# A change to a kernel

A Trainium2 kernel in Tile. Each change is traced through the code before it is run; then its result is given, and at the end why.

## The inputs

From the reference program:

~~~python
D_MODEL = 1024
BATCH = 1
SEQ = 256
DEPTH = 2
DEC_BATCH = 1
DEC_SEQ = 1024
PAST_LEN = 256
GRID_W = 64
HEAD_DIM = 64
CHUNK = 128
A_WIDTH = D_MODEL // 2
A_GROUPS = 4
A_GROUP_CH = A_WIDTH // A_GROUPS
B_HEADS = (D_MODEL // 2) // HEAD_DIM
B_KV_HEADS = B_HEADS // 4
C_HEADS = D_MODEL // HEAD_DIM
NA_MAX_ROWS = 8
NA_COLS = 16
D_FF = ((8 * D_MODEL // 3 + 255) // 256) * 256
ROPE_BASE = 10000.0
EPS = 1e-6
Q_BLOCK = 128
N_EVEN = (DEPTH + 1) // 2
N_ODD = DEPTH // 2
EVEN_SPLITS = (A_WIDTH, 2 * A_WIDTH, 2 * A_WIDTH + B_HEADS * HEAD_DIM, 2 * A_WIDTH + (B_HEADS + B_KV_HEADS) * HEAD_DIM)
EVEN_IN = 2 * A_WIDTH + (B_HEADS + 2 * B_KV_HEADS) * HEAD_DIM
ODD_IN = 3 * C_HEADS * HEAD_DIM
NEG = -1e30
kernel_name = 'hybrid_gmlp_gqa_natten_prefix_dit_step'
_drawn_inputs = setup_inputs
def setup_inputs(seed: int = 0) -> dict:
    key = jax.random.key(seed)
    ks = iter(jax.random.split(key, 32))
    def nrm(shape, scale):
        return jax.random.normal(next(ks), shape, jnp.float32) * scale
    def gain(shape):
        return 1.0 + nrm(shape, 0.01)
    d = D_MODEL
    return {
        'x_prompt': nrm((BATCH, SEQ, d), 1.0),
        'x_sample': nrm((DEC_BATCH, DEC_SEQ, d), 1.0),
        'cache_attn_k': nrm((DEC_BATCH, N_EVEN, PAST_LEN, B_KV_HEADS, HEAD_DIM), 1.0),
        'cache_attn_v': nrm((DEC_BATCH, N_EVEN, PAST_LEN, B_KV_HEADS, HEAD_DIM), 1.0),
        'cache_na_k': nrm((DEC_BATCH, N_ODD, PAST_LEN, C_HEADS, HEAD_DIM), 1.0),
        'cache_na_v': nrm((DEC_BATCH, N_ODD, PAST_LEN, C_HEADS, HEAD_DIM), 1.0),
        'c': nrm((DEC_BATCH, d), 1.0),
        'c_ctx': nrm((d,), 1.0),
        'mod_w': nrm((DEPTH, d, 6 * d), 0.5 * d ** -0.5),
        'mod_b': nrm((DEPTH, 6 * d), 0.01),
        'norm_mix_pre': gain((DEPTH, d)),
        'norm_mix_post': gain((DEPTH, d)),
        'norm_ffn_pre': gain((DEPTH, d)),
        'norm_ffn_post': gain((DEPTH, d)),
        'even_w_in': nrm((N_EVEN, d, EVEN_IN), d ** -0.5),
        'even_w_out': nrm((N_EVEN, d, d), d ** -0.5),
        'sgu_w': nrm((N_EVEN, A_GROUPS, CHUNK, CHUNK), CHUNK ** -0.5),
        'sgu_b': gain((N_EVEN, A_GROUPS, CHUNK)),
        'sgu_norm': gain((N_EVEN, A_WIDTH)),
        'q_norm': gain((N_EVEN, HEAD_DIM)),
        'k_norm': gain((N_EVEN, HEAD_DIM)),
        'odd_w_in': nrm((N_ODD, d, ODD_IN), d ** -0.5),
        'odd_w_out': nrm((N_ODD, d, d), d ** -0.5),
        'na_rpb': nrm((N_ODD, C_HEADS, 2 * NA_MAX_ROWS - 1, 2 * NA_COLS - 1), 0.02),
        'ffn_w_in': nrm((DEPTH, d, 2 * D_FF), d ** -0.5),
        'ffn_w_out': nrm((DEPTH, D_FF, d), D_FF ** -0.5),
    }
def setup_inputs(seed=0):
    import zlib
    import numpy as np
    out = dict(_drawn_inputs(seed))
    spreads = {}
    factors = {'cache_attn_k': 8.0,
     'cache_attn_v': 8.0,
     'norm_mix_pre': 5.597,
     'norm_mix_post': 8.0,
     'norm_ffn_pre': 8.0,
     'norm_ffn_post': 8.0,
     'sgu_b': 8.0,
     'sgu_norm': 8.0,
     'q_norm': 8.0,
     'k_norm': 5.868,
     'na_rpb': 196.133,
     'cache_na_k': 8.0,
     'cache_na_v': 8.0}
    for name, (base, spread) in spreads.items():
        noise = np.random.default_rng([zlib.crc32(name.encode()), seed]).standard_normal(out[name].shape)
        drawn = base * np.exp(spread * noise) if base else spread * noise
        out[name] = __import__('jax').numpy.asarray(drawn.astype(out[name].dtype))
    for name, factor in factors.items():
        out[name] = (out[name] * factor).astype(out[name].dtype)
    return out
~~~

## The kernel

This version passes the check below. Parts that the changes do not touch are left out, as marked.

~~~python
import itertools
from contextlib import ExitStack
import numpy as np
import concourse.bass as bass
import concourse.tile as tile
from concourse import mybir
from concourse._compat import with_exitstack
from concourse.masks import make_identity
F32 = mybir.dt.float32
F32R = mybir.dt.float32r
BF16 = mybir.dt.bfloat16
AF = mybir.ActivationFunctionType
ALU = mybir.AluOpType
AX = mybir.AxisListType
P = 128
D = 1024
KT = D // P
# ... lines 18 to 37 left out
def trunk_kernel(ctx: ExitStack, tc: tile.TileContext, A: dict, O: dict):
    nc = tc.nc
    PE, ACT, DVE, POOL, SP = nc.tensor, nc.scalar, nc.vector, nc.gpsimd, nc.sync
    sb = ctx.enter_context(tc.tile_pool(name="sb", bufs=1))
    ps = ctx.enter_context(tc.tile_pool(name="ps", bufs=1, space=bass.MemoryType.PSUM))
    dr = ctx.enter_context(tc.tile_pool(name="dr", bufs=1, space=bass.MemoryType.DRAM))
    count = [0]
    def name(s):
        count[0] += 1
        return f"{s}_{count[0]}"
    def tile_of(tag, bufs, slot):
        def make(shape, dt=F32):
            size = int(np.prod(shape[1:])) * (2 if dt == BF16 else 4)
            assert size <= slot, (tag, shape)
            return sb.tile(list(shape), dt, tag=tag, bufs=bufs, name=name(tag))
        return make
    wt = tile_of("w", 8, 4096)
    raw = tile_of("raw", 3, 4096)
    s5 = tile_of("s5", 17, 5120)
    t2 = tile_of("t2", 5, 2048)
    def sm(n):
        return sb.tile([P, n], F32, tag=f"sm{n}", bufs=12 if n == 1 else 4, name=name("sm"))
    def bank(shape=(P, 512)):
        return ps.tile(list(shape), F32, tag="B", bufs=3, name=name("B"))
    def bank_c(shape=(P, 512)):
        return ps.tile(list(shape), F32, tag="C", bufs=1, name=name("C"))
    def bank2(shape=(P, 1024)):
        return ps.tile(list(shape), F32, tag="A", bufs=2, name=name("A"))
# ... lines 66 to 110 left out
    def at_each(items, events):
        return [(start + at, lambda fn=fn, item=item: fn(item)) for start, item in items for at, fn in events]
    def weave(timeline, until=1000.0):
        in_order = [fn for _, fn in sorted([*timeline, (until, None)], key=lambda e: e[0])]
# ... lines 115 to 119 left out
    def pipeline(items, *stages):
        items = list(items)
        for step in range(len(items) + max(lag for lag, _ in stages)):
# ... lines 123 to 130 left out
        (eng or DVE).tensor_tensor(lo, src, f32(hi), op=ALU.subtract)
    def wload(i, make=None, eng=None, land=None):
        r = (land or raw)([P, 1024])
        SP.dma_start(r, A["wall"][i])
        make = make or wt
        h, l = make([P, 1024], F32R), make([P, 1024], F32R)
        split(h, l, r, eng or POOL)
        return h, l
    def mm3_steps(out, terms, per=1000):
        n = len(terms)
        for i, (sh, sl, mh, ml) in enumerate(terms):
# ... lines 142 to 146 left out
    def mm3(out, terms):
        for _ in mm3_steps(out, terms):
            pass
    def rstd_of(ss, n, scale, eps=EPS):
        v, r = sm(n), sm(n)
        DVE.tensor_scalar(v, ss, scale, eps, op0=ALU.mult, op1=ALU.add)
        POOL.tensor_tensor(r, v, mhalf[:, 0:n], op=ALU.pow)
        return r
    def finish(gen):
        for _ in gen:
            pass
    def filler(gen):
        def fill(n):
            for _ in range(n):
                next(gen, None)
        return fill
    def mod_load(l, part, k, make):
        r = make([P, D])
        SP.dma_start(r, A["mod_w"][l, rows(k), part * D : (part + 1) * D])
        return r
    def mod_put(l, w, what, res):
        tr = bank_c((P, 4, 64))
        for b in range(4):
            PE.transpose(tr[:, b, :], res[:, b * P : (b + 1) * P], ident[0:64, 0:64])
        tv = tr.rearrange("p b (j r) -> p b j r", j=2)
        for r in range(2):
# ... lines 173 to 176 left out
            else:
                gg = gpre[:, l, w, :].rearrange("p (j b) -> p j b", b=4)
                DVE.scalar_tensor_tensor(dst, src, 1.0, gg, op0=ALU.add, op1=ALU.mult)
    def first_mods():
        parts = [(part, k) for part in range(2) for k in range(KT)]
        there = {item: mod_load(0, *item, wt) for item in parts[:KT]}
        acc, res = {}, {}
        for part, k in parts:
            if k == 0:
                acc[part] = [bank((64, 512)) for _ in range(2)]
# ... lines 187 to 191 left out
            if part == 0:
                there[1, k] = mod_load(0, 1, k, wt)
            yield
            if k == KT - 1:
                for j in range(2):
                    h = slice(32 * j, 32 * j + 32)
                    DVE.tensor_tensor(res[part][h], acc[part][j][h], res[part][h], op=ALU.add)
                mod_put(0, 0, part, res[part])
                yield
    def mod_steps(l, part):
        total = [s5([P, D]) for _ in range(2)]
# ... lines 203 to 206 left out
        for k in range(KT):
# ... lines 208 to 211 left out
            for c in range(2):
                if k == 0:
                    DVE.tensor_scalar(total[c], r, cond[:, k, c : c + 1], None, op0=ALU.mult)
                else:
                    DVE.scalar_tensor_tensor(total[c], r, cond[:, k, c : c + 1], total[c], op0=ALU.mult, op1=ALU.add)
# ... lines 217 to 219 left out
        acc = bank_c()
# ... lines 221 to 223 left out
        DVE.tensor_tensor(res, acc[0:64], res, op=ALU.add)
# ... lines 225 to 234 left out
    def sumsq(src, n=D):
        junk, ss = t2([P, n], BF16), sm(1)
# ... lines 237 to 243 left out
    def prenorm_cols(t, xh, l, w, wide, lo=None):
        if wide:
            tr = bank2((P, KT, P))
            trs = [tr[:, k, :] for k in range(KT)]
        else:
            trs = []
            for _ in range(2):
                tr = bank((P, 4, P))
                trs += [tr[:, k, :] for k in range(4)]
# ... lines 253 to 269 left out
    def postnorm(y, xt, gate, dst):
        rs = rstd_of(sumsq(y), 1, 1.0 / D)
        nx = s5([P, D])
        DVE.scalar_tensor_tensor(nx, y, rs, gate, op0=ALU.mult, op1=ALU.mult)
        DVE.tensor_tensor(nx, nx, xt, op=ALU.add)
        SP.dma_start(dst, nx)
        return nx
    ORDER = (2, 3, 4, 5, 6, 7, 8, 9, 0, 1)
# ... lines 278 to 284 left out
        DVE.tensor_tensor(kl[a], src, h, op=ALU.subtract)
        ACT.copy(kh[o], src)
        DVE.tensor_tensor(kl[o], src, h, op=ALU.subtract)
    def put_o(o, dst, base):
        a, other = halves(base)
        ACT.copy(dst, o[other, :])
        DVE.tensor_tensor(dst, o[a, :], dst, op=ALU.add)
    class Job:
        def pair(self):
            th = wt([P, 2, 512], F32R)
            return th[:, 0], th[:, 1]
        def turn(self, i):
            if i >= len(self.groups):
                return
            tr, at = bank(), 0
            for _, qs in self.groups[i][1]:
                for a, col in qs:
                    PE.transpose(tr[:, at : at + P], self.p[a][:, col : col + P], ident)
                    at += P
            self.t[i] = tr, at
        def hi(self, i):
            if i >= len(self.groups):
                return
            tr, n = self.t[i]
            th, tl = self.pair()
            self.t[i] = tr, n, th, tl
            ACT.copy(th[:, 0:n], tr[:, 0:n])
        def lo(self, i):
            if i >= len(self.groups):
                return
            tr, n, th, tl = self.t[i]
            DVE.tensor_tensor(tl[:, 0:n], tr[:, 0:n], f32(th[:, 0:n]), op=ALU.subtract)
        def values(self, i):
# ... lines 318 to 320 left out
            if out not in self.o:
                self.o[out] = bank((P, 256))
# ... lines 323 to 326 left out
            _, _, th, tl = self.t.pop(i)
            at = 0
            for kt, qs in entries:
                n, o0 = P * len(qs), qs[0][0] * P
                for part in (th, tl):
                    self.left[out] -= 1
                    PE.matmul(self.o[out][:, o0 : o0 + n], self.value(kt), part[:, at : at + n], start=first, stop=self.left[out] == 0)
                    first = False
                at += n
    def run_jobs(jobs, slots, depth, extra, engines):
        live, n, more = {}, 0, True
        with tc.manual_schedule(engines=engines):
            while more or live:
# ... lines 340 to 343 left out
                for i in range(slots):
# ... lines 345 to 349 left out
                    for _, fn in sorted(now, key=lambda e: e[0]):
# ... lines 351 to 355 left out
    st = {}
# ... lines 357 to 363 left out
    with tc.manual_schedule(engines=every):
        front_load(ORDER[0])
        steps = first_mods()
        for _ in range(2):
            next(steps)
        front_rows(ORDER[0])
        for _ in range(10):
            next(steps)
        kv_raw = [s5([P, 1024]) for _ in range(2)]
        for i in range(2):
            SP.dma_start(kv_raw[i], A["wall"][U_KV + i])
        st["tr", ORDER[0]] = tr = bank2((P, KT, P))
        for k in range(KT):
            PE.transpose(tr[:, k, :], st["xh", ORDER[0]][:, k, :], ident)
        for _ in range(5):
            next(steps)
# ... lines 380 to 384 left out
    front_load(ORDER[1])
    early_tiles = ORDER[:1]
    q_raw = [s5([P, 1024]) for _ in range(4)]
# ... lines 388 to 396 left out
    def head_squares(n, src, nh, tmp):
        sq, ss = tmp[:, 0, 0 : nh * 64], sm(nh)
        ACT.activation(sq, src, AF.Square, bias=zerob)
        DVE.tensor_reduce(ss, sq.rearrange("p (h d) -> p h d", d=64), axis=AX.X, op=ALU.add)
        st[n] = src, nh, tmp, ss
    def head_rstd(n):
        src, nh, tmp, ss = st[n]
        st[n] = src, nh, tmp, rstd_of(ss, nh, 1.0 / 64)
    def head_scale(n, what):
        src, nh, tmp, rs = st[n]
        q3 = tmp[:, 1, 0 : nh * 64].rearrange("p (h d) -> p h d", d=64)
        DVE.tensor_tensor(q3, src.rearrange("p (h d) -> p h d", d=64), rs[:, :, None].to_broadcast([P, nh, 64]), op=ALU.mult)
        DVE.tensor_tensor(q3, q3, gains[:, None, what].to_broadcast([P, nh, 64]), op=ALU.mult)
    def head_turn(n, t):
        _, nh, tmp, _ = st[n]
        if t < 2:
            return
        sq, qn = tmp[:, 0, 0 : nh * 64], tmp[:, 1, 0 : nh * 64]
        q3 = qn.rearrange("p (h d) -> p h d", d=64)
        qv = qn.rearrange("p (h a b c) -> p h a b c", a=2, b=2, c=16)
        ov = sq.rearrange("p (h a b c) -> p h a b c", a=2, b=2, c=16)
        sv = rope[:, 1, t - 2, :].rearrange("p (a b c) -> p a b c", a=2, b=2)
        for b in range(2):
            DVE.tensor_tensor(ov[:, :, :, b, :], qv[:, :, :, 1 - b, :], sv[:, None, :, b, :].to_broadcast([P, nh, 2, 16]), op=ALU.mult)
        POOL.tensor_tensor(q3, q3, rope[:, 0, t - 2, None, :].to_broadcast([P, nh, 64]), op=ALU.mult)
    def head_sum(n, t):
        _, nh, tmp, _ = st[n]
        if t > 1:
            DVE.tensor_tensor(tmp[:, 1, 0 : nh * 64], tmp[:, 1, 0 : nh * 64], tmp[:, 0, 0 : nh * 64], op=ALU.add)
    def in_proj_rows(acc, t, units, nk, n):
        terms = []
        for k in range(KT):
            h, l = units[k // nk]
            c = slice((k % nk) * n, (k % nk + 1) * n)
            terms.append((hh[:, k, rows(t)], hl[:, k, rows(t)], h[:, c], l[:, c]))
        mm3(acc, terms)
    kh0 = [s5([P, 1280], F32R) for _ in range(2)]
    kl0 = [s5([P, 1280], F32R) for _ in range(2)]
    v0 = [s5([P, 10, P], F32R) for _ in range(2)]
    kvp = s5([P, 2, 2, 256], F32R)
    def front_square(t):
        if t not in early_tiles:
            st["xh", t], st["ss", t] = s5([P, KT, P]), sm(1)
            ACT.activation(st["xh", t].rearrange("p k f -> p (k f)"), st["x", t], AF.Square, bias=zerob, accum_out=st["ss", t])
    def front_rstd(t):
        if t not in early_tiles:
            st["rs", t] = rstd_of(st.pop(("ss", t)), 1, 1.0 / D)
    def front_hat(t):
        if t not in early_tiles:
            xh = st["xh", t].rearrange("p k f -> p (k f)")
            DVE.tensor_scalar(xh, st.pop(("x", t)), st.pop(("rs", t)), None, op0=ALU.mult)
    def front_turn(t):
        if t in early_tiles:
            return
        st["tr", t] = tr = bank2((P, KT, P))
        for k in range(KT):
            PE.transpose(tr[:, k, :], st["xh", t][:, k, :], ident)
    def front_mod(t, half):
        xh, tr, m = st["xh", t], st["tr", t], mods[:, 0, 0, 0 if t < 2 else 1]
        for k in range(4 * half, 4 * half + 4):
            ACT.activation(xh[:, k, :], tr[:, k, :], AF.Identity, bias=m[:, 1, k : k + 1], scale=m[:, 0, k : k + 1])
    def front_hi(t):
        DVE.tensor_copy(hh[:, :, rows(t)], st["xh", t])
    def front_lo(t):
        POOL.tensor_tensor(hl[:, :, rows(t)], st.pop(("xh", t)), f32(hh[:, :, rows(t)]), op=ALU.subtract)
    def front_kv(t):
        st["kv", t] = acc = bank((P, 256))
        in_proj_rows(acc, t, kv_units, 4, 256)
    def front_q(t):
        st["q", t] = acc = bank()
        in_proj_rows(acc, t, q_units, 2, 512)
    def kv_squares(t):
        head_squares(("k", t), st["kv", t][:, 0:P], 2, t2([P, 2, P]))
    def kv_values(t):
        acc = st["kv", t]
        vt = acc[:, P:].rearrange("p (g d) -> p g d", g=2)
        if t < 2:
            v32 = t2([P, P])
            DVE.tensor_copy(v32, acc[:, P:])
            SP.dma_start(O["attn_v"][rows(t), :], v32)
        for g in range(2):
            vd = vp[:, g, t, :] if t < 2 else v0[g][:, t - 2, :]
            split(vd[:, 0:64], vd[:, 64:128], vt[:, g, :])
    def front_keys(t):
# ... lines 481 to 487 stand in the diff
        for g in range(2):
            src = tr[64 * g : 64 * g + 64, :]
            if t < 2:
                put_k(kvp[:, g, 0, rows(t)], kvp[:, g, 1, rows(t)], src, 64 * g)
            else:
                put_k(kh0[g][:, rows(t - 2)], kl0[g][:, rows(t - 2)], src, 64 * g)
    def q_squares(t):
        head_squares(("qn", t), st.pop(("q", t)), 8, (raw if t < 2 else s5)([P, 2, 512]))
    def front_queries(t):
        qr = st.pop(("qn", t))[2][:, 1, :]
        st["qt", t] = tr = bank((P, 4, P))
        for j in range(4):
            PE.transpose(tr[:, j, :], qr[:, rows(j)], ident)
    def q_store(t):
        qt = t2([P, 4, P])
        ACT.copy(qt, st.pop(("qt", t)))
        SP.dma_start(q_d[:, :, rows(t)].rearrange("k p t -> p k t"), qt)
    for i in range(4):
        q_units.append((wt([P, 1024], F32R), wt([P, 1024], F32R)))
        split(*q_units[i], q_raw[i], DVE if i % 2 else POOL)
    def cache_steps():
        kv = raw([P, 2, 384])
        for g in range(2):
            SP.dma_start(kv[:, g, 0:256], A["ck0"][g])
            SP.dma_start(kv[:, g, 256:].rearrange("p (t d) -> p t d", d=64), A["cv0"][g])
        yield
        for g in range(2):
            split(kh0[g][:, 1024:], kl0[g][:, 1024:], kv[:, g, 0:256], POOL)
# ... lines 516 to 523 stand in the diff
        def steps():
            for g in range(2):
                d4 = q[g].rearrange("p (j b) c -> p j b c", b=2)
                for b in range(2):
                    a, o = halves(64 * b)
                    ACT.copy(d4[a, :, b], src[g][a])
                    POOL.tensor_tensor(d4[o, :, b], src[g][a], f32(d4[a, :, b]), op=ALU.subtract)
                    yield
        return q, steps()
# ... lines 533 to 539 stand in the diff
        r = mod_load(l, part, 0, raw)
        yield
        acc = bank2()
        for k in range(KT):
            for j in range(2):
                PE.matmul(acc[0:32, 512 * j : 512 * j + 512], cond32[:, k], r[:, 512 * j : 512 * j + 512], start=k == 0, stop=k == KT - 1)
            if k < KT - 1:
                r = mod_load(l, part, k + 1, raw)
                yield
        bias = raw([32, 2, 512])
        for j in range(2):
            SP.dma_start(bias[:, j], A["mod_b"][l, part, 32 * j : 32 * j + 32])
        yield
# ... lines 553 to 570 stand in the diff
            self.q, self.g, self.store_to = q[h // 4][:, h % 4], h // 4, store
            self.p, self.t, self.o, self.left = [None, None], {}, {}, {}
            self.s, self.sm = [None, None], sm(12)
            self.groups = [(0, [(kt, [(0, kt * P), (1, kt * P)]) for kt in (2 * i, 2 * i + 1)]) for i in range(5)]
        def value(self, kt):
            return v0[self.g][:, kt, :]
        def scores(self, a):
            kh, kl = kh0[self.g], kl0[self.g]
            self.s[a] = bank2()
            for c in range(2):
                qs, cc = self.q[:, rows(a)], slice(c * 512, c * 512 + 512)
                PE.matmul(self.s[a][:, cc], qs, kh[:, cc], start=True, stop=False)
                PE.matmul(self.s[a][:, cc], qs, kl[:, cc], start=False, stop=True)
        def cached_scores(self):
            kh, kl = kh0[self.g], kl0[self.g]
            self.x = bank_c((P, 2, 256))
            for a in range(2):
                PE.matmul(self.x[:, a, :], self.q[:, rows(a)], kh[:, 1024:], start=True, stop=False)
                PE.matmul(self.x[:, a, :], self.q[:, rows(a)], kl[:, 1024:], start=False, stop=True)
        def maxima(self, a):
            m = self.sm[:, 0:4].rearrange("p (a c) -> p a c", c=2)
            if a == 2:
                DVE.tensor_reduce(m[:, :, 1], self.x, axis=AX.X, op=ALU.max, negate=True)
            else:
# ... lines 595 to 601 stand in the diff
            src, dst = (self.x[:, a, :], self.p[a][:, 1024:]) if c else (self.s[a], self.p[a][:, 0:1024])
            z = 4 + 2 * a + c
# ... lines 604 to 610 stand in the diff
        def store(self):
            self.store_to(self.o.pop(0))
        events = table(
            [(0.5, "scores", 0), (1.1, "maxima", 0), (1.5, "cached_scores"), (2.1, "maxima", 2), (2.34, "bias", 0)],
            [(2.5, "scores", 1), (3.44, "maxima", 1), (4.16, "exp", 0, 0), (4.36, "exp", 0, 1), (4.86, "scale", 0)],
            [(4.98, "bias", 1), (5.38, "exp", 1, 1), (7.01, "exp", 1, 0), (7.68, "scale", 1)],
            [(at, "turn", i) for i, at in enumerate((10.1, 10.69, 12.1, 12.11, 12.68))],
            [(at, "hi", i) for i, at in enumerate((10.37, 11.13, 12.37, 13.37, 14.37))],
            [(at, "lo", i) for i, at in enumerate((10.43, 11.43, 12.43, 13.43, 15.21))],
            [(at, "values", i) for i, at in enumerate((12.69, 14.3, 14.69, 15.69, 16.74))], [(17.17, "store")],
        )
    class Prompt(Job):
        def __init__(self, heads, store):
            n = len(heads)
            self.heads, self.store_to = heads, store
            self.p, self.t, self.o, self.left = [None, None], {}, {}, {}
            self.s, self.sm = {}, sm(24)
            self.groups = [(i, [((i, kt), [(0, i * 256 + kt * P), (1, i * 256 + kt * P)]) for kt in range(2)]) for i in range(n)]
        def value(self, at):
            return self.heads[at[0]][2](at[1])
        def scores(self, i):
            if i >= len(self.heads):
                return
            if i % 2 == 0:
                self.s[i // 2] = bank2((P, 2, 2, 256))
            q, keys, _ = self.heads[i]
            for a in range(2):
                s = self.s[i // 2][:, i % 2, a, :]
                PE.matmul(s, q(a), keys(0), start=True, stop=False)
                PE.matmul(s, q(a), keys(1), start=False, stop=True)
        def maxima(self, i):
            if i < len(self.heads):
                DVE.tensor_reduce(self.sm[:, 2 * i : 2 * i + 2], self.s[i // 2][:, i % 2], axis=AX.X, op=ALU.max, negate=True)
        def exps(self, i):
            if i >= len(self.heads):
                return
            for a in range(2):
                if i == 0:
                    self.p[a] = s5([P, 256 * len(self.heads)])
                ACT.activation(
                    self.p[a][:, 256 * i : 256 * i + 256], self.s[i // 2][:, i % 2, a, :], AF.Exp,
                    bias=self.sm[:, 2 * i + a : 2 * i + a + 1], accum_out=self.sm[:, 8 + 4 * a + i : 9 + 4 * a + i],
                )
        def scale(self, a):
            n = len(self.heads)
            z, p = self.sm[:, 16 + 4 * a : 16 + 4 * a + n], self.p[a].rearrange("p (h k) -> p h k", k=256)
            DVE.reciprocal(z, self.sm[:, 8 + 4 * a : 8 + 4 * a + n])
            POOL.tensor_tensor(p, p, z[:, :, None].to_broadcast([P, n, 256]), op=ALU.mult)
        def store(self, i):
            if i < len(self.heads):
                self.store_to(self.o.pop(i), i)
    def small_pair(_):
        return t2([P, 512], F32R), t2([P, 512], F32R)
    class Prompt0(Prompt):
        pair = small_pair
        events = [
            (0.643, "scores", 0), (1.643, "scores", 1), (2.016, "maxima", 0), (2.643, "scores", 2), (2.887, "exps", 0),
            (3.016, "maxima", 1), (3.643, "scores", 3), (4.016, "maxima", 2), (4.613, "maxima", 3), (4.999, "exps", 1),
            (5.442, "exps", 2), (6.276, "exps", 3), (6.859, "scale", 0), (7.919, "scale", 1), (10.037, "turn", 0),
            (10.2, "hi", 0), (10.3, "lo", 0), (11.037, "turn", 1), (11.2, "hi", 1), (11.3, "lo", 1), (12.037, "turn", 2),
            (12.2, "hi", 2), (12.3, "lo", 2), (12.6, "values", 0), (13.037, "turn", 3), (13.044, "store", 0), (13.2, "hi", 3),
            (13.3, "lo", 3), (13.448, "values", 1), (14.044, "store", 1), (14.297, "values", 2), (15.044, "store", 2),
            (15.179, "values", 3), (16.044, "store", 3),
        ]
    todo = [(iq, h) for iq in range(4) for h in range(8)] + [(4, 0), (4, 4)]
    osts, parts = {}, iter(())
    def latent_job(n):
        nonlocal parts
        if n >= len(todo):
            return None
        iq, h = todo[n]
        if h == 0:
            osts[iq] = raw([P, 4, 256])
        if iq < 4 and h == 3:
            qs[iq + 1], parts = query_load(qpairs[iq + 1])
        q, ost, t0 = qs[iq], osts[iq], qpairs[iq][0] * P
        def store(o, i=0):
            base = 64 * ((h + i) % 2)
            put_o(o, ost[base : base + 64, (h + i) // 2, :], base)
            if h + i == 7:
# ... lines 691 to 694 left out
        head = (lambda i: (lambda a: q[g][:, i, rows(a)], lambda part: kvp[:, g, part], lambda kt: vp[:, g, kt, :]))
# ... lines 696 to 699 left out
    def late_split(i, eng):
        v_units[i] = wt([P, 1024], F32R), wt([P, 1024], F32R)
        split(*v_units[i], st.pop(("vu", i)), eng)
    def first_gate_v(t, acc):
        st["acc", t] = acc
        terms = []
        for k in range(KT):
# ... lines 707 to 710 left out
            for i, (a, b) in enumerate(((hh, h), (hh, l), (hl, h))):
                PE.matmul(acc, a[:, k, rows(t)], b[:, c], start=k + i == 0, stop=k == KT - 1 and i == 2)
    gate_gens = {}
    def late_gate(i):
        if i not in gate_gens:
            gate_gens[i] = first_gate_v(ORDER[i], bank2()[:, 0:512] if i else bank_c())
        next(gate_gens[i], None)
    def latent_extra(n, i):
        return [(i + 0.95, lambda: next(parts, None))] + [(i + at, lambda: rest.pop(0)()) for at in (0.3, 0.6, 0.93)][: len(rest)] + [
# ... lines 720 to 743 left out
    def gelu_inner(item):
        tmp = st["tmp", item]
        DVE.tensor_scalar(tmp, tmp, 0.044715, 1.0, op0=ALU.mult, op1=ALU.add)
# ... lines 747 to 749 left out
    def gelu_outer(item):
        acc = st.pop(("acc", item))
        st["ge", item] = ge = t2(acc.shape)
        DVE.scalar_tensor_tensor(ge, st["tmp", item], 1.0, acc, op0=ALU.add, op1=ALU.mult)
    def gate_v(t):
        if t in ORDER[2:]:
            st["acc", t] = acc = bank()
            in_proj_rows(acc, t, v_units, 2, 512)
    def v_stats(t):
        stats, mv = sm(6), sm(2)
# ... lines 760 to 773 left out
    def u_split(g):
        make = wt if g else s5
        u_units[g] = make([P, 1024], F32R), make([P, 1024], F32R)
        split(*u_units[g], st.pop(("u", g)), POOL)
    def gate_u(item):
        (c0, n), g = item
        uh, ul = u_units[g]
        st["acc", item] = acc = bank((P, n))
# ... lines 782 to 789 left out
    def mix_bias(item):
        (c0, n), g = item
        tmp, mix = st["tmp", item], st.pop(("mix", item))
        DVE.tensor_tensor(
            tmp.rearrange("p (t q) -> p t q", q=P), mix.rearrange("p (t q) -> p t q", q=P),
            sgun[:, 1, g * P : g * P + P][:, None, :].to_broadcast([P, n // P, P]), op=ALU.add,
# ... lines 796 to 805 left out
    def o_split(i):
        make = s5 if i < 4 else wt
        early_w[i] = make([P, 1024], F32R), make([P, 1024], F32R)
        split(*early_w[i], st.pop(("ow", i)), DVE if i in (3, 5, 6, 7) else POOL)
    u_items, at = [], 10.0
# ... lines 811 to 815 left out
    weave([
        *at_each(enumerate(ORDER), [
# ... lines 818 to 820 left out
        *at_each(u_items, [
# ... lines 822 to 824 left out
        *at_each([(6.374, 0), (7.213, 3), (7.397, 1), (7.806, 2)], [(0.0, u_load)]),
        *at_each([(6.794, 0), (8.864, 1), (9.292, 2), (10.287, 3)], [(0.0, u_split)]),
        *[(0.408 + 0.9 * i, lambda: next(mod_part, None)) for i in range(21)],
        *at_each([(11.273, 4), (12.956, 0), (13.628, 1), (17.123, 2), (17.532, 5), (18.49, 3), (18.961, 6), (22.872, 7)], [(0.0, o_load)]),
        *at_each([(11.751, 4), (13.177, 0), (14.701, 1), (17.77, 2), (18.789, 3), (19.594, 5), (19.616, 6), (29.901, 7)], [(0.0, o_split)]),
    ])
    finish(mod_part)
    def out_proj(l, w, xsrc, dst, early=None):
# ... lines 833 to 845 left out
        def product(t):
# ... lines 847 to 857 left out
            if early:
                DVE.tensor_tensor(y[:, 0:512], y[:, 0:512], early[t], op=ALU.add)
# ... lines 860 to 864 left out
        pipeline(ORDER, (0, load), (1, product), (3 if early else 2, lambda t: t in ORDER[-DEFER:] or cols(t)), (1, norms))
        return [lambda t=t: cols(t) for t in ORDER[-DEFER:]]
    def ffn(l, ubase, xsrc, dst, extra, before, after=()):
        y = {t: s5([P, D]) for t in ORDER}
# ... lines 869 to 890 left out
        def output(item):
# ... lines 892 to 894 left out
            for i in range(n // P):
                for half in range(2):
                    part = bank()
# ... lines 898 to 902 left out
                    else:
                        DVE.tensor_tensor(yt, yt, part, op=ALU.add)
# ... lines 905 to 915 left out
        def t_add(t):
            nx, gy, rs = st["nx", t], st.pop(("gy", t)), st.pop(("rs", t))
            n = D // 2 if l and t < 2 else D
            for c in range(0, D, n):
                cols = slice(c, c + n)
                DVE.scalar_tensor_tensor(nx[:, cols], gy[:, cols], rs, nx[:, cols], op0=ALU.mult, op1=ALU.add)
# ... lines 922 to 933 left out
        def norms(c):
            tiles = range(c[0] // P, (c[0] + c[1]) // P)
            todo.extend((clock[0] + at + i * by, lambda fn=fn, t=t: fn(t)) for i, t in enumerate(tiles) for at, by, fn in steps)
# ... lines 937 to 944 left out
        items += [(m, c) for i, c in enumerate(CH) for m in (last[::-1] if i % 2 else last)]
        ends = {max(i for i, item in enumerate(items) if item[1] == c) for c in CH}
        for i, item in enumerate(items):
# ... lines 948 to 953 left out
            for j, _ in enumerate(product(item)):
                if j >= late:
                    for _ in range(2):
                        next(sums, None)
# ... lines 958 to 968 left out
        def onward():
            while taken[0] < min(len(done), len(after)):
                if next(after[taken[0]], after) is not after:
                    return
                taken[0] += 1
        for _ in output(items[-1]):
# ... lines 975 to 986 left out
    class Pair:
        def __init__(self, n):
            self.n, self.st = n, {}
            self.kh, self.kl, self.v, self.q, self.pk, self.bt, self.cc = ([None, None] for _ in range(7))
            self.units, self.under_way = [None] * 3, {}
        def go_on(self, name, *args):
            if (name, args) not in self.under_way:
                self.under_way[name, args] = getattr(self, name)(*args)
            next(self.under_way[name, args])
        def in_proj(self, i):
            self.st["kqv"[i]] = dst = s5([P, TOK])
            h, l = self.units[i]
            for c0, n in CH:
                cols = slice(c0, c0 + n)
                acc = bank_c((P, n))
# ... lines 1002 to 1004 left out
        def load_unit(self, i):
            r = wt([P, 1024])
            SP.dma_start(r, A["wall"][U_I1 + 3 * self.n + i])
            yield
            self.units[i] = wt([P, 1024], F32R), wt([P, 1024], F32R)
# ... lines 1010 to 1038 left out
        def queries(self, j, half=None, eng=POOL):
            if not half:
                self.q[j] = wt([P, NL], F32R)
# ... lines 1042 to 1046 left out
        def values(self, j, half):
# ... lines 1048 to 1050 left out
            tr = bank((P, 4, 64))
            for t in range(4):
                PE.transpose(tr[:, t, :], self.st["v"][b : b + 64, rows(2 + 4 * half + t)], ident[b : b + 64, b : b + 64])
            yield
            d = self.v[j][:, 4 * half : 4 * half + 4, :]
            split(d[:, :, 0:64], d[:, :, 64:128], tr)
# ... lines 1057 to 1068 left out
        def prompt_rows(self):
            tr, kv = bank((P, 4, P)), t2([P, 4, P])
            for i in range(2):
                PE.transpose(tr[:, i, :], self.st["k"][:, rows(i)], ident)
                PE.transpose(tr[:, 2 + i, :], self.st["v"][:, rows(i)], ident)
            yield
            ACT.copy(kv, tr)
# ... lines 1076 to 1088 left out
    def first_products(c, per=2):
        c0, n = c
        cols = slice(c0, c0 + n)
        for i, what in enumerate("kqv"):
# ... lines 1093 to 1096 left out
            acc = bank_c((P, n))
# ... lines 1098 to 1106 left out
    def by_turns(*gens):
        gens = list(gens)
        while gens:
            gens = [g for g in gens if next(g, gens) is not gens]
# ... lines 1111 to 1121 left out
    class Window(Job):
        pair = small_pair
        def __init__(self, pr, j, qq, store):
            self.pr, self.j, self.qq, self.store_to = pr, j, qq, store
            self.p, self.t, self.o, self.left = [None, None], {}, {}, {}
            self.s, self.sm = [None, None], sm(12)
# ... lines 1128 to 1145 left out
        def value(self, kt):
            return self.pr.v[self.j][:, kt, :]
# ... lines 1148 to 1154 left out
        def maxima(self, a):
            n, s, bt = P * self.window(a)[1], self.s[a], self.pr.bt[self.j]
            f = FIRST.get(2 * self.qq + a, 256)
            mc, m, nm = (self.sm[:, 3 * a + i : 3 * a + i + 1] for i in range(3))
            DVE.tensor_reduce(mc, s[:, 256:512], axis=AX.X, op=ALU.max)
            win = s[:, 512 : 512 + n]
            DVE.tensor_tensor_reduce(win, win, bt[:, f : f + n], 1.0, mc, ALU.add, ALU.max, m)
            DVE.tensor_scalar(nm, m, -1.0, None, op0=ALU.mult)
        def exp(self, a):
            n = 256 + P * self.window(a)[1]
            self.p[a] = p = s5([P, 640])
            ACT.activation(p[:, 0:n], self.s[a][:, 256 : 256 + n], AF.Exp, bias=self.sm[:, 3 * a + 2 : 3 * a + 3], accum_out=self.sm[:, 6 + a : 7 + a])
        def scale(self, a):
            n, z = 256 + P * self.window(a)[1], self.sm[:, 8 + a : 9 + a]
            DVE.reciprocal(z, self.sm[:, 6 + a : 7 + a])
# ... lines 1170 to 1187 left out
    for _ in range(2):
        pairs[1].go_on("load_unit", 0)
    o_w, o_sums, o_there = [None] * 8, {}, set()
    def o_load(k0, cols, make, eng=POOL, nk=2):
        n = cols.stop - cols.start
        r = make([P, nk, n])
# ... lines 1194 to 1196 left out
        o_there.add((k0, cols.start))
        yield
    def o_unit(i, land, make, eng=POOL):
# ... lines 1200 to 1202 left out
        h, lo = make([P, 1024], F32R), make([P, 1024], F32R)
# ... lines 1204 to 1206 left out
    def o_products():
        at = 0
        for c0, n in CH:
            while not all((k, c0) in o_there for k in (0, 2, 4)) or not o_w[2]:
                yield
            for t in range(c0 // P, (c0 + n) // P):
                if at % 2 == 0:
                    pair = s5([P, 2, 512])
                acc = bank_c()
# ... lines 1216 to 1227 left out
    early = [
        (244.86, 250.1, o_unit(0, wt, wt)), (251.05, 256.21, o_load(0, col[0], s5, DVE)),
        (250.18, 260.71, o_load(2, col[0], wt)), (250.88, 259.71, o_load(4, col[0], wt, DVE)),
        (258.86, 261.86, o_unit(1, s5, wt)), (258.87, 262.96, o_unit(2, s5, wt)), (263.69, 267.69, o_load(0, col[1], s5)),
# ... lines 1232 to 1238 left out
    def window_job(n):
# ... lines 1240 to 1250 left out
        if r == 4:
# ... lines 1252 to 1256 left out
            head = (lambda j: (lambda a: pr.pk[j][:, 2, rows(a)], lambda part: pr.pk[j][:, part], lambda kt: pr.prompt_values(j)[:, kt, :]))
# ... lines 1258 to 1279 left out
    for pr in pairs:
# ... lines 1281 to 1287 left out
        if pr is not first:
            for i in range(3):
                gen = pr.in_proj(i)
                for j in range(12):
                    put_at(36 * pr.n - 32 + 12 * i + j + PRODUCT, lambda gen=gen: next(gen, None))
    gen = first_products(CH[2], 1000)
    for i in range(3):
        put_at(i + PRODUCT, lambda gen=gen: next(gen, None))
    o_steps = o_products()
    for i in range(256, 300):
        put_at(i + PRODUCT, lambda: next(o_steps, None))
    for *when, gen in early:
        for at in when:
            put_at(at, lambda gen=gen: next(gen, None))
# ... lines 1302 to 1315 left out
def _rope_tables():
# ... lines 1317 to 1321 left out
    c = np.concatenate([cos[0], cos[0], cos[1], cos[1]], axis=1)
    s = np.concatenate([-sin[0], sin[0], -sin[1], sin[1]], axis=1)
    return np.stack([c, s]).reshape(2, 8, P, 64).transpose(2, 0, 1, 3).reshape(P, 16, 64)
def _window_bias(rpb):
# ... lines 1326 to 1335 left out
    return np.concatenate(out, axis=2)
def layout(i):
# ... lines 1338 to 1342 left out
    z["mod_b"] = np.repeat(i["mod_b"].reshape(2, 6, 2, 512), 32, axis=2)
    pre = np.stack([i["norm_mix_pre"], i["norm_ffn_pre"]], axis=1)
    z["gpre"] = pre.reshape(2, 2, KT, P).transpose(3, 0, 1, 2)
    z["gpost"] = np.stack([i["norm_mix_post"], i["norm_ffn_post"]], axis=1)
# ... lines 1347 to 1350 left out
    def ffn_units(l):
        g, up = _units_m(i["ffn_w_in"][l][:, 0:FF]), _units_m(i["ffn_w_in"][l][:, FF:])
        o = i["ffn_w_out"][l].reshape(MT, P, D)
        return [np.stack([g, up, o], axis=1).reshape(-1, P, 1024)]
# ... lines 1355 to 1357 left out
    u += [np.stack([k, q, v], axis=1).reshape(-1, P, 1024)]
# ... lines 1359 to 1364 left out
    def cache_k(c):
        kt = c[0, 0].transpose(1, 2, 0)
        return np.concatenate([kt, kt], axis=1)
# ... lines 1368 to 1396 left out
~~~

## The check

Each version is built for the chip and then run in the instruction-level simulator with its race detector on. The run must end, and the outputs must be finite and agree with the reference within bounds. A version can fail by a data race, a semaphore race, a deadlock, NaN or inf, wrong values, a read of memory that it has not written, or a refusal by the build. The simulator fills memory that was never written with NaN and refuses most reads of bytes that still belong to an earlier tile. Tile gives a tile its slot at its first write; tiles of one tag take their slots in the order in which the code first writes them, while other ready work may be reordered; a deadlock over slots is found when the kernel is built.

## Change 1, to the kernel above

~~~diff
--- before.py
+++ after.py
@@ -481,7 +481,7 @@
         kr = st.pop(("k", t))[2][:, 1, :]
         if t < 2:
             SP.dma_start(O["attn_k"][rows(t), :], kr)
-        st["kt", t] = tr = bank_c((P, P))
+        st["kt", t] = tr = (bank if t < 2 else bank_c)((P, P))
         PE.transpose(tr, kr, ident)
     def front_put(t):
         tr = st.pop(("kt", t))
@@ -516,8 +516,8 @@
             cv = kv[:, g, 256:].rearrange("p (t d) -> p t d", d=64)
             split(v0[g][:, 8:10, 0:64], v0[g][:, 8:10, 64:128], cv, POOL)
         yield
-    def query_load(tiles):
-        q = [wt([P, 4, 256], F32R) for _ in range(2)]
+    def query_load(tiles, make=wt):
+        q = [make([P, 4, 256], F32R) for _ in range(2)]
         src = [raw([P, 2, 256]) for _ in range(2)]
         for g in range(2):
             SP.dma_start(src[g], q_d[2 * g : 2 * g + 2, :, tiles[0] * P : tiles[0] * P + 256].rearrange("k p t -> p k t"))
@@ -533,7 +533,7 @@
     cached, qs = cache_steps(), {}
     def first_queries():
         nonlocal qparts
-        qs[0], qparts = query_load(qpairs[0])
+        qs[0], qparts = query_load(qpairs[0], s5)
     qpairs, qparts = [(2, 3), (4, 5), (6, 7), (8, 9), (0, 1)], None
     def gate_steps(l, w):
         part = 3 * w + 2
@@ -553,18 +553,20 @@
         DVE.tensor_tensor(bias, acc[0:32].rearrange("p (j n) -> p j n", j=2), bias, op=ALU.add)
         SP.dma_start(gate_d[l, w].rearrange("r (j n) -> r j n", j=2), bias[0:2])
     front_part = gate_steps(0, 0)
+    q_steps = [
+        (3.384, front_q), (3.733, q_squares), (3.736, lambda t: head_rstd(("qn", t))), (4.064, lambda t: head_scale(("qn", t), 1)),
+        (4.125, lambda t: head_turn(("qn", t), t)), (4.756, lambda t: head_sum(("qn", t), t)), (5.662, front_queries), (6.089, q_store),
+    ]
     rest = weave(at_each(enumerate(ORDER), [
         (0.06, front_load), (0.857, front_square), (0.95, front_rstd),
         (0.95, lambda t: next(front_part, None)), (1.303, front_hat), (1.66, front_turn), (1.875, lambda t: front_mod(t, 0)),
         (2.234, lambda t: front_mod(t, 1)), (2.286, front_hi), (2.44, front_lo), (2.827, front_kv), (3.102, kv_squares),
-        (3.136, lambda t: head_rstd(("k", t))), (3.384, front_q), (3.641, kv_values), (3.692, lambda t: head_scale(("k", t), 0)),
-        (3.733, q_squares), (3.736, lambda t: head_rstd(("qn", t))), (3.949, lambda t: head_turn(("k", t), t)),
-        (4.064, lambda t: head_scale(("qn", t), 1)), (4.125, lambda t: head_turn(("qn", t), t)), (4.35, lambda t: head_sum(("k", t), t)),
-        (4.756, lambda t: head_sum(("qn", t), t)), (4.913, front_keys), (5.662, front_queries), (5.677, front_put), (6.089, q_store),
-    ]) + [
-        (1.502, lambda: next(cached)), (3.684, lambda: next(cached)), (13.45, first_queries), (13.6, lambda: next(qparts)),
-        (13.65, lambda: next(qparts)), (13.7, lambda: next(qparts)), (13.75, lambda: next(qparts)),
-    ], 14.5)
+        (3.136, lambda t: head_rstd(("k", t))), (3.641, kv_values), (3.692, lambda t: head_scale(("k", t), 0)),
+        (3.949, lambda t: head_turn(("k", t), t)), (4.35, lambda t: head_sum(("k", t), t)), (4.913, front_keys), (5.677, front_put),
+    ]) + at_each([(i if t > 1 else i + 2.2, t) for i, t in enumerate(ORDER)], q_steps) + [
+        (1.502, lambda: next(cached)), (3.684, lambda: next(cached)), (12.2, first_queries), (12.3, lambda: next(qparts)),
+        (12.4, lambda: next(qparts)), (12.5, lambda: next(qparts)), (12.6, lambda: next(qparts)),
+    ], 12.7)
     finish(front_part)
     class Latent(Job):
         def __init__(self, q, h, store):
@@ -595,7 +597,7 @@
                 DVE.tensor_reduce(m[:, a, 0:1], self.s[a], axis=AX.X, op=ALU.max, negate=True)
         def bias(self, a):
             m = self.sm[:, 2 * a : 2 * a + 2]
-            DVE.tensor_tensor(self.sm[:, 8 + a : 9 + a], m[:, 0:1], m[:, 1:2], op=ALU.min)
+            DVE.tensor_reduce(self.sm[:, 8 + a : 9 + a], m, axis=AX.X, op=ALU.min)
         def exp(self, a, c):
             if self.p[a] is None:
                 self.p[a] = s5([P, 1280])
@@ -604,7 +606,7 @@
             ACT.activation(dst, src, AF.Exp, bias=self.sm[:, 8 + a : 9 + a], accum_out=self.sm[:, z : z + 1])
         def scale(self, a):
             z, p = self.sm[:, 10 + a : 11 + a], self.p[a]
-            DVE.tensor_tensor(z, self.sm[:, 4 + 2 * a : 5 + 2 * a], self.sm[:, 5 + 2 * a : 6 + 2 * a], op=ALU.add)
+            DVE.tensor_reduce(z, self.sm[:, 4 + 2 * a : 6 + 2 * a], axis=AX.X, op=ALU.add)
             DVE.reciprocal(z, z)
             for c in (slice(0, 640), slice(640, 1280)):
                 POOL.tensor_tensor(p[:, c], p[:, c], z.to_broadcast([P, 640]), op=ALU.mult)
~~~

### Trace

1. Hunks in order.
 - `front_keys`: the transpose target for t < 2 moves from tag "C" (one slot) to tag "B" (three slots), same shape `(P, P)`.
 - `query_load(tiles, make=wt)`: the q tiles take a tag by argument.
 - `first_queries` passes `s5`: two F32R tiles of 4096 B in tag "s5" (17 slots of 5120 B).
 - `q_steps`: the eight query steps become a list of their own, started at i for t > 1 and at i + 2.2 for t = 0, 1. `first_queries` moves from 13.45 to 12.2, its four `next` calls to 12.3 to 12.6, and `until` from 14.5 to 12.7.
 - `Latent.bias` and `Latent.scale`: `tensor_tensor` on two columns becomes `tensor_reduce` on a `[P, 2]` slice of `self.sm`.

2. What moves into `rest`? ORDER puts t=9 at i=7, t=0 at i=8, t=1 at i=9. After 12.7 remain, sorted: keys0 12.913, k-turn1 12.949, q_store9 13.089, k-sum1 13.35, front_q0 13.584, put0 13.677, keys1 13.913, q_squares0 13.933, rstd0 13.936, scale0 14.264, turn0 14.325, front_q1 14.584, put1 14.677, q_squares1 14.933, rstd1 14.936, sum0 14.956, scale1 15.264, turn1 15.325, queries0 15.862, sum1 15.956, store0 16.289, queries1 16.862, store1 17.289. That is 23 entries. Each tile's own steps stay in order: q, squares, rstd, scale, turn, sum, queries, store.

3. Are they all run? `latent_extra` pops three per step at 0.3, 0.6, 0.93, cut by `[: len(rest)]`: seven steps of 3 and one of 2, so the list empties in the eighth step, near time 7.6 of the job timeline. The run lines of `run_jobs` are left out; the printed slice fits any remainder.

4. Tag "B", three slots, over the first part. One period: kv accumulator 2.827 to 3.692 (`head_scale` reads it last), q 3.384 to 4.064, q transpose 5.662 to 6.089. Modulo 1 that is .827–1.692, .384–1.064, .662–1.089. At .67 the old kv, q and transpose are live: 3. At .9 new kv, q, transpose: 3. At 1.5 kv and the next q: 2. The limit holds, and these times are unchanged for t > 1.

5. Tag "B" at the tail, with the new key tiles: kv1 11.827–12.692, tr9 12.662–13.089, kt0 12.913–13.677, q0 13.584–14.264, kt1 13.913–14.677, q1 14.584–15.264, tr0 15.862–16.289, tr1 16.862–17.289. The most at one time is 2. Does a latent job want a bank in between? Its first `turn` is at 10.1 and its first output bank at 12.69, while `rest` ends near 7.6. No cyclic wait over "B" follows.

6. Tag "C", one slot. The last t ≥ 2 key tile is t=9: 11.913 to 12.677, before 12.7. Job 0 then takes C with `cached_scores` at 1.5 and holds it until `exp 1,1` at 5.38. keys0 and keys1 run at steps 0 and 2 of that job; on C, keys1 would have been written between them. The new `bank if t < 2` takes them off it, so this closes.

7. Tag "A", two slots: the last `front_turn` is at 10.66, read by `front_mod` at 10.875 and 11.234. `gate_steps` needs first next r0, then seven loads, then the bias step, then the end: 10 calls, and there are 10 items at i + 0.95. It is over at 9.95. Nothing in `rest` takes A.

8. Tag "w", eight slots. `q_units` holds 4 × 2 = 8, now until front_q1, the twelfth pop (step 3). Who writes "w" before? Old `first_queries` would have; hence `s5`. Latent `pair` is first used at `hi` 10.37. `query_load(qpairs[1])` comes at h == 3, the fourth job. Lines 720 to 743, which hold further extras such as `late_split`, are left out; no printed line puts a "w" write before step 3.

9. Tag "s5". At 12.2 the x-hat tiles are done (front_lo(1) 11.44), and the head temporary of t=9 is closing at 12.662. A latent job takes two `p` tiles from 4.16 to 12.68, so three overlapping jobs would take 6, total 16. The q pair is released after the eighth job's scores. Slot size: 4096 ≤ 5120, so the assert holds. Tiles of the unseen extras cannot be counted.

10. Tag "raw", three slots. Front: src0 and src1 at 12.2, last read by the split steps at 12.6. All four yields (g 2 × b 2) are matched by four `next` calls, so q[0] and q[1] are wholly written before job 0. Then q_squares0 and q_squares1 take one each, last read in front_queries. `osts[0]` gets its slot only at its first write, `put_o` at 17.17. At most 2 are live in `rest`; no crossing.

11. Are the rows in `q_d` written before being loaded? qpairs[0] = (2, 3): q_store at 6.089 and 7.089, read at 12.2. (4, 5) stores at 8.089, 9.089. (8, 9): store9 is the third pop, loaded in the job with iq = 2, h = 3. (0, 1): store1 is the last pop, loaded at n = 27. The Trainium skill's DMA page says a dependent DMA must wait on the earlier one's semaphore; Tile makes that wait from the accesses. kvp rows 0 and 1 are put in steps 1 and 4, and Prompt0 is n = 32 and later.

12. Do the moved steps still find their names? `st["xh", t]` is popped by front_lo, and front_q reads hh, hl and `q_units`. `st["q", t]` is popped by q_squares once per t; `("qn", t)` by front_queries once. `st["kv", t]` serves only the k steps, whose times are unchanged. k's t2 temporaries of t=0 and 1 live 11.102–12.913 and 12.102–13.913 on the timeline, with v32 and q_store beside them: below 5 slots.

13. `Latent.bias`: m columns 2a, 2a+1. `maxima(a)` writes column 2a, `maxima(2)` writes m[:, :, 1], columns 1 and 3. bias 0 at 2.34 follows 1.1 and 2.1; bias 1 at 4.98 follows 3.44. The inputs are negated maxima, and min over both is what the pair form gave. Output `[P, 1]`, input `[P, 2]`, SBUF fp32, reduced along the free axis, which VectorE does.

14. `Latent.scale`: columns 4+2a and 5+2a are written by `exp` at z = 4 + 2a + c. scale 0 at 4.86 follows 4.16 and 4.36; scale 1 at 7.68 follows 5.38 and 7.01. The slice end 6+2a is exclusive: columns 4, 5 and 6, 7. Output columns 10, 11 do not overlap it. The fp32 sum of two is unchanged. The reciprocal reads z right after; the Trainium skill warns that the drain does not make a same-engine read-after-write safe, and Tile supplies that semaphore.

15. PSUM access: put_k reads kt0 by ACT and DVE in one bank, a collision if they coincide. The skill's Tile-independent rule is to guard by bank; Tile's bank tracking serializes the two engines on one tensor, and two live tiles do not share a bank.

16. Weighing: every printed ring stays within its slots, each moved read follows its write, and the reduces have the same value. The riskiest new access is the late front_q1 holding all eight "w" slots into job 0; it closes on the first `pair` write at 10.37, with the unseen extras as the remainder of doubt (a slot deadlock). The forecast is a pass.

Verdict before the run: it passes the check (chance of passing: 83 in 100).

### Result

The version passed the check. It also gave the right result on a Trainium2 chip.

## Why change 1 passed

A near version deadlocked:

~~~text
DeadlockException: Deadlock detected!
Tile C_261_1537 (needed by I-1538, InstMatmult from kernel.py::485) is waiting for a slot of tag 'C' of pool 'ps' (bufs=1); all of that tag's slots are held by C_258_1491.
If the tiles on a line above must be live at the same time, raise bufs= for their tag or give some of them another tag.
  line 1388, in kernel: with tile.TileContext(nc) as tc:
~~~

From that version to this one:

~~~diff
--- before.py
+++ after.py
@@ -482,5 +482,5 @@
         if t < 2:
             SP.dma_start(O["attn_k"][rows(t), :], kr)
-        st["kt", t] = tr = bank_c((P, P))
+        st["kt", t] = tr = (bank if t < 2 else bank_c)((P, P))
         PE.transpose(tr, kr, ident)
     def front_put(t):
~~~

The easiest place to break is tag "C", which has one slot. Moving `until` from 14.5 to 12.7 puts keys0 and keys1 (12.913, 13.913) into `rest`. They are pops 1 and 7, so `latent_extra` runs them in step 0 and step 2, taking its `i` as job 0's time (the loop is left out). Job 0's `cached_scores` takes the "C" slot at 1.5 through `self.x = bank_c((P, 2, 256))`, and the last reader is `exp` 1,1 at 5.38.

With `bank_c`, keys1's transpose would stand on the TensorE queue behind `scores` 1 and wait for that slot. The slot frees only after `exp` 1,1, which stands on the ScalarE queue behind put1's `ACT.copy` (pop 13, step 4), and that copy reads keys1's transpose: a cycle.

The near version's message names the key transpose by its line, not its `t`: C_261_1537, needed by I-1538 from `PE.transpose(tr, kr, ident)`, is held up by C_258_1491. That it is keys1 follows from the event times. The holder is likely `self.x`; the message does not name its line. The two versions differ only in `(bank if t < 2 else bank_c)`. "B" has three slots and at most two live tiles in the printed tail.

The rule comes from the message and the code: a one-slot tag cannot be requested, on in-order queues, when work its holder still needs stands behind the new tile's write or its readers.

The trace in hindsight. The forecast was right. Step 6 decided it: it put `cached_scores` between keys0 and keys1 and held the slot to 5.38, though it did not spell out the cycle.

Step 12: "serves only the k steps" is false; `kv_values` also reads `st["kv", t]`, at the unchanged 3.641. Step 16: "riskiest new access is the late front_q1" is a judgement that the runs do not test; the near version shows that a spilled key tile left on "C" deadlocks, which this version has already mended.

Guesses on the left-out `run_jobs`: step 9's "three overlapping jobs", step 10's "At most 2 are live" (job 3's `query_load` adds two `raw` tiles at an unprinted time), step 8's quiet "w" before step 3. The pass settles that no slot deadlock arises there, not those counts. The separately reported chip run was also right.

To carry over. When a trimmed timeline spills steps into a following manually scheduled job, check each spilled tile's one-slot tag against the job's holder: whether the holder's release needs later work on a queue where the spilled write, or a reader of that tile, would wait.
